# A change to a kernel

A Trainium2 kernel in raw Bass. Each change is traced through the code before it is run; then its result is given, and at the end why.

## The inputs

From the reference program:

~~~python
D_MODEL = 1024
BATCH = 1
SEQ = 256
DEPTH = 2
N_A_LAYERS = (DEPTH + 1) // 2
N_B_LAYERS = DEPTH // 2
N_DENSE = (DEPTH + 1) // 2
N_MOE = DEPTH // 2
MLA_HEADS = 8
QK_NOPE = 128
QK_ROPE = 64
V_HEAD = 128
Q_LORA = 384
KV_LORA = 256
ROPE_THETA = 10000.0
Q_BLOCK = 128
SWA_HEADS = 16
SWA_KV_HEADS = 2
SWA_HEAD_DIM = 64
WINDOW = 128
BLOCK = 128
REL_BUCKETS = 32
REL_MAX_DIST = 128
D_FF = 2816
N_EXPERTS = 8
TOP_K = 2
D_FF_EXPERT = 3584
EPS = 1e-6
NEG_INF = -1e30
kernel_name = "yoco_mla_swa_sink_t5_moe_trunk"
_drawn_inputs = setup_inputs
def setup_inputs(seed: int = 0) -> dict:
    key = jax.random.key(seed)
    ks = iter(jax.random.split(key, 40))
    f32 = jnp.float32
    def w(shape, fan_in):
        return jax.random.normal(next(ks), shape, f32) * (fan_in ** -0.5)
    def gain(shape):
        return 1.0 + 0.1 * jax.random.normal(next(ks), shape, f32)
    def small(shape, s=0.02):
        return s * jax.random.normal(next(ks), shape, f32)
    x = jax.random.normal(next(ks), (BATCH, SEQ, D_MODEL), f32)
    offset = jax.random.randint(next(ks), (BATCH, 1), 0, 1024, dtype=jnp.int32)
    positions = (offset + jnp.arange(SEQ, dtype=jnp.int32)[None, :]).astype(jnp.int32)
    kvw = SWA_KV_HEADS * SWA_HEAD_DIM
    return {
        "x": x,
        "positions": positions,
        "mla_w_in": w((N_A_LAYERS, D_MODEL, Q_LORA + KV_LORA + QK_ROPE), D_MODEL),
        "mla_g_q": gain((N_A_LAYERS, Q_LORA)),
        "mla_g_kv": gain((N_A_LAYERS, KV_LORA)),
        "mla_w_uq": w((N_A_LAYERS, Q_LORA, MLA_HEADS * (QK_NOPE + QK_ROPE)), Q_LORA),
        "mla_w_ukv": w((N_A_LAYERS, KV_LORA, MLA_HEADS * (QK_NOPE + V_HEAD)), KV_LORA),
        "mla_w_o": w((N_A_LAYERS, MLA_HEADS * V_HEAD, D_MODEL), MLA_HEADS * V_HEAD),
        "kv_g": gain((D_MODEL,)),
        "kv_w": w((D_MODEL, 2 * kvw), D_MODEL),
        "kv_b": small((2 * kvw,)),
        "swa_w_q": w((N_B_LAYERS, D_MODEL, SWA_HEADS * SWA_HEAD_DIM), D_MODEL),
        "swa_b_q": small((N_B_LAYERS, SWA_HEADS * SWA_HEAD_DIM)),
        "swa_sinks": small((N_B_LAYERS, SWA_HEADS), 0.5),
        "swa_w_o": w((N_B_LAYERS, SWA_HEADS * SWA_HEAD_DIM, D_MODEL), SWA_HEADS * SWA_HEAD_DIM),
        "swa_b_o": small((N_B_LAYERS, D_MODEL)),
        "rel_bias": small((REL_BUCKETS, SWA_HEADS), 0.5),
        "g_attn": gain((DEPTH, D_MODEL)),
        "g_ffn": gain((DEPTH, D_MODEL)),
        "ffn_w_gate": w((N_DENSE, D_MODEL, D_FF), D_MODEL),
        "ffn_w_up": w((N_DENSE, D_MODEL, D_FF), D_MODEL),
        "ffn_w_down": w((N_DENSE, D_FF, D_MODEL), D_FF),
        "moe_w_router": w((N_MOE, D_MODEL, N_EXPERTS), D_MODEL),
        "moe_w_gate": w((N_MOE, N_EXPERTS, D_MODEL, D_FF_EXPERT), D_MODEL),
        "moe_w_up": w((N_MOE, N_EXPERTS, D_MODEL, D_FF_EXPERT), D_MODEL),
        "moe_w_down": w((N_MOE, N_EXPERTS, D_FF_EXPERT, D_MODEL), D_FF_EXPERT),
        "g_final": gain((D_MODEL,)),
    }
def setup_inputs(seed=0):
    import zlib
    import numpy as np
    out = dict(_drawn_inputs(seed))
    spreads = {}
    factors = {'swa_b_q': 5.837, 'swa_sinks': 7.107}
    for name, (base, spread) in spreads.items():
        noise = np.random.default_rng([zlib.crc32(name.encode()), seed]).standard_normal(out[name].shape)
        drawn = base * np.exp(spread * noise) if base else spread * noise
        out[name] = __import__('jax').numpy.asarray(drawn.astype(out[name].dtype))
    for name, factor in factors.items():
        out[name] = (out[name] * factor).astype(out[name].dtype)
    return out
~~~

## The kernel

This version passes the check below. Parts that the changes do not touch are left out, as marked.

~~~python
from contextlib import ExitStack
import numpy as np
import concourse.bass as bass
from concourse import mybir
ALU = mybir.AluOpType
# ... lines 6 to 11 stand in the diff
D = 1024
KD = D // P
S = 256
TT = S // P
# ... lines 16 to 21 left out
AH, KVH, HD = 16, 2, 64
G = AH // KVH
# ... lines 24 to 26 left out
DFF = 2816
FC = 512
FCH = (DFF + FC - 1) // FC
# ... lines 30 to 37 stand in the diff
RING = 7
SLOT = 4096
C_ID, C_TRI, C_ONE, C_MLA, C_WIN, C_IOTA = 0, 128, 256, 384, 768, 1024
C_E8 = C_IOTA + SLOTS
# ... lines 42 to 44 left out
C_N = C_MH + TT
V_GA0, V_GF0, V_GA1, V_KVG, V_GQ, V_GKV, V_KVB, V_BQ = 0, 8, 16, 24, 32, 35, 37, 38
V_N = V_BQ + G
# ... lines 48 to 73 left out
class Semaphores:
    def __init__(self, sem):
# ... lines 76 to 90 left out
        self.act_chain = sem("act_chain")
# ... lines 92 to 98 left out
        self.xT_mm = sem("xT_mm")
        self.xT_ready = sem("xT_ready")
# ... lines 101 to 129 left out
        self.h_attn0 = sem("h_attn0")
        self.fgu_mm = sem("fgu_mm")
# ... lines 132 to 138 stand in the diff
        self.onehot_ready = sem("onehot_ready")
        self.bias_mm = sem("bias_mm")
# ... lines 141 to 165 left out
        self.counts_ready = sem("counts_ready")
# ... lines 167 to 172 stand in the diff
        self.y_ready_a = sem("y_ready_a")
        self.y_ready_v = sem("y_ready_v")
        self.y_last = sem("y_last")
# ... lines 176 to 184 left out
def build(nc, x, positions, w_in, g_q, g_kv, w_uq, w_ukv, w_o, kv_g, kv_w, kv_b, swa_w_q, swa_b_q,
# ... lines 186 to 193 stand in the diff
        ring = sb("ring", [P, RING, SLOT])
        h = sb("h", [P, TT, D])
        xn = sb("xn", [P, TT, D])
        xT = sb("xT", [P, KD, S])
        xT2 = sb("xT2", [P, KD, S])
        arena = sb("arena", [P, 12288])
        cst = sb("cst", [P, C_N])
        vecs = sb("vecs", [V_N, P])
        vecT = sb("vecT", [P, V_N])
# ... lines 203 to 211 left out
        slots = sb("slots", [P, TT, ITEMS_MAX + 1])
# ... lines 213 to 215 left out
        ident = cst[:, C_ID:C_ID + P]
        def gcol(base, k):
            return vecT[:, base + k:base + k + 1]
        used = [0]
        def carve(n, pattern=None, **dims):
            v = arena[:, used[0]:used[0] + n]
            used[0] += n
            return v.rearrange(pattern, **dims) if pattern else v
# ... lines 224 to 234 left out
        cosn = carve(TT * 2 * HALF, "p (t n) -> p t n", t=TT)
        ang = carve(6 * TT * HALF, "p (a t n) -> p a t n", a=6, t=TT)
        rtmp = carve(2 * MH * HALF, "p (a n) -> p a n", a=2)
        mstat = carve(MH * 8, "p (k n) -> p k n", k=MH)
# ... lines 239 to 251 stand in the diff
        posk = sb("posk", [P, 64])
        tabs_h = sb("tabs_h", [P, 2, 64])
        tabs = sb("tabs", [P, 64])
        used[0] = 0
        Q_BANK = (0, 5, 5, 5)
        sqT = carve(G * S, "p (k n) -> p k n", k=G)
# ... lines 258 to 265 stand in the diff
        used[0] = 0
        sel = carve(TT * SLOTS, "p (t n) -> p t n", t=TT)
        selg = carve(TT * SLOTS, "p (t n) -> p t n", t=TT)
        sgt = carve(TT * P, "p (t n) -> p t n", t=TT)
        xgT = carve(KD * SLOTS, "p (k n) -> p k n", k=KD)
        hh = carve(2 * FC, "p (a n) -> p a n", a=2)
        sg = carve(2 * FC, "p (a n) -> p a n", a=2)
        upl = carve(2 * FC, "p (a n) -> p a n", a=2)
        hhT = carve(2 * 4 * SLOTS, "p (a j n) -> p a j n", a=2, j=4)
        ysb = carve(D)
        grow = carve(D)
# ... lines 277 to 290 stand in the diff
        stream = [
            ("win_q", win[:, :, 0:QL], KD, QL, s.latq_mm, 2),
            ("win_kv", win[:, :, QL:QL + KVL + ROPE], KD, KVL + ROPE, s.latkv_mm, 2),
# ... lines 294 to 296 left out
            ("wo0", wo[:, :, 0:512], KD, 512, s.wo_mm, 4),
            ("wo1", wo[:, :, 512:1024], KD, 512, s.wo_mm, 4),
# ... lines 299 to 317 stand in the diff
            ("wq1", swq[:, 4:8, :], 4, D, s.sq_mm, 4),
            ("swo0", swo[:, :, 0:512], KD, 512, s.swo_mm, 4),
# ... lines 320 to 337 stand in the diff
        pieces += [("d", ECH - 2), ("d", ECH - 1)]
# ... lines 339 to 355 stand in the diff
            for t, landed in enumerate((s.x_loaded0, s.x_loaded1)):
                sp.dma_start(h[:, t, :], x[0, t * P:(t + 1) * P, :]).then_inc(landed, 16)
# ... lines 358 to 369 left out
            sp.dma_start(cst[:], consts).then_inc(s.consts_loaded, 16)
# ... lines 371 to 386 stand in the diff
                    else:
                        k0, c0 = pieces[m - RING]
                        sp.wait_ge(s.down_mm if k0 == "d" else s.gu_mm, i * ECH + (c0 + 2))
                    if kind == "d":
# ... lines 391 to 397 stand in the diff
            sp.wait_ge(s.counts_ready, 1)
            items = sp.value_load(n_items[0:1, 0:1], min_val=NE, max_val=ITEMS_MAX)
# ... lines 400 to 407 left out
        def _(pool):
# ... lines 409 to 450 left out
        def _(act):
# ... lines 452 to 477 left out
            for n in range(4):
                t, half = n // 2, n % 2
                act.wait_ge(s.ukv_v_mm, n + 1)
                act.copy(v_rows[:, t, half * 512:(half + 1) * 512], ps[:, n, :]).then_inc(s.v_ready, 1)
            for i in range(MH + 1):
# ... lines 483 to 489 left out
                if i >= 1:
                    act.wait_ge(s.pT_mm, i)
# ... lines 492 to 516 stand in the diff
            for t in range(TT):
                act.wait_ge(s.sv_mm, t + 1)
                act.copy(sv[:, t, :], ps[:, 7 if t == 0 else 5, 0:P]).then_inc(s.sv_ready, 1)
# ... lines 520 to 561 left out
            def silu_and_last(i, c, narrow):
                a = c % 2
                act.wait_ge(s.gu_mm, i * ECH + (c + 2))
                act.wait_ge(s.hh_ready, i * (2 * ECH) + (2 * max(c - 1, 0) + 1))
                if narrow:
                    act.activation(sg[0:NARROW, a, :], ps[0:NARROW, 2 * a, :], ACT.Silu).then_inc(s.sg_ready, 1)
# ... lines 568 to 576 stand in the diff
                m = NARROW if narrow else SLOTS
                act.copy(hhT[:, c % 2, :, 0:m], ps[:, 4, 0:4 * SLOTS].rearrange("p (j n) -> p j n", j=4)[:, :, 0:m]).then_inc(s.hhT_ready, 1)
            act.sem_inc(s.sg_ready, 1)
# ... lines 580 to 586 left out
            def act_item(i, narrow):
# ... lines 588 to 595 left out
                act.copy(xgT[:, 4:8, :].rearrange("p k n -> p (k n)"), ps[:, 3, 0:4 * SLOTS]).then_inc(s.xgT_ready_a, 1)
                hhT_evac(i, ECH - 1, narrow)
                act.wait_ge(s.down_mm, i * ECH + (ECH + 1))
# ... lines 599 to 606 stand in the diff
                with act.If(many > 0):
# ... lines 608 to 619 left out
        def _(pe):
# ... lines 621 to 744 left out
            out_product("wo", oT, 0, 1, s.wo_mm)
# ... lines 746 to 787 stand in the diff
                else:
                    pe.wait_ge(s.bias_ready, 2 * r)
                for j in range(2):
                    pe.matmul(ps[:, 7, j * 64:(j + 1) * 64], onehot[:, r % 2, j, P:S], tabs[:], start=True, stop=True)
# ... lines 792 to 819 stand in the diff
                if t == 1:
                    rows_to_T(2, 1, 0)
                pe.wait_ge(s.xT_ready, 10 + 4 * t)
# ... lines 823 to 914 left out
            def gather():
                for k in range(KD):
                    for t in range(TT):
# ... lines 918 to 934 stand in the diff
                piece_here(pe, i, "u", c)
# ... lines 936 to 938 left out
                if c != 1:
                    pe.wait_ge(s.hh_ready, i * (2 * ECH) + (2 * max(c - 1, 0) + 1))
                wg, wu = piece("g", c), piece("u", c)
                for k in range(KD):
                    if narrow:
                        lhs = xgT[:, k, 0:NARROW]
# ... lines 945 to 951 stand in the diff
                if j == 0:
                    pe.wait_ge(s.y_ready_a, i + 1)
                    pe.wait_ge(s.y_ready_v, i + 1)
# ... lines 955 to 969 left out
            def down(i, c, narrow):
# ... lines 971 to 976 left out
                for j in range(4):
                    if narrow:
                        lhs = hhT[:, c % 2, j, 0:NARROW]
                        first, last = c == 0 and j == 0, c == ECH - 1 and j == 3
# ... lines 981 to 988 stand in the diff
            pe.wait_ge(s.sel_ready, 3)
# ... lines 990 to 1018 left out
        def _(dve):
# ... lines 1020 to 1038 left out
            def evac_xT(n, t, off, dst, gain):
                dve.wait_ge(s.xT_mm, 2 * n + t + 1)
                for b in range(2):
                    src = ps[:, off + 2 * t + b, :].rearrange("p (k n) -> p k n", k=4)
                    o = dst[:, 4 * b:4 * b + 4, t * P:(t + 1) * P]
                    if gain is None:
                        dve.tensor_copy(o, src).then_inc(s.xT_ready, 1)
                    else:
                        g = vecT[:, gain + 4 * b:gain + 4 * b + 4].unsqueeze(2).to_broadcast([P, 4, P])
                        dve.tensor_tensor(o, src, g, ALU.mult).then_inc(s.xT_ready, 1)
# ... lines 1049 to 1143 left out
            dve.tensor_tensor(tabs[:].rearrange("p (k g v) -> p k v g", k=4, v=KVH), by_h[0], by_h[1], ALU.subtract).then_inc(s.delta_ready, 1)
            link(dve.tensor_copy(sinks[:].rearrange("p (g v) -> p v g", v=KVH), sinks_h[:].rearrange("p (v g) -> p v g", v=KVH)))
            def add_out(n, mm, done):
                t, half = n // 2, n % 2
# ... lines 1148 to 1161 stand in the diff
                for j in range(2):
                    dve.tensor_scalar(onehot[:, r % 2, j, :], posq[:], posk[:, 2 * r + j:2 * r + j + 1], None, ALU.is_ge).then_inc(s.onehot_ready, 1)
            def bias_out(r):
                dve.wait_ge(s.bias_mm, r + 1)
                for dst, c0, nk, m in ((bias1, 0, 4, C_WIN), (bias0, 128, 2, C_WIN + P)):
                    src = ps[:, 7, c0:c0 + nk * 32].rearrange("p (j k h) -> p j k h", j=2, k=nk)
# ... lines 1168 to 1208 stand in the diff
            def swa_scores(q):
# ... lines 1210 to 1302 left out
            def add_rows(i, j):
                t, half = j // 2, j % 2
# ... lines 1305 to 1307 left out
            def dve_item(i, narrow):
# ... lines 1309 to 1312 left out
                for t in range(TT):
                    dve.tensor_scalar(sel[:, t, :], iota, slots[:, t, bass.ds(i + 1, 1)], None, ALU.is_equal).then_inc(s.sel_ready, 1)
                for c in range(ECH):
                    a = c % 2
                    dve.wait_ge(s.sg_ready, i * (4 * ECH) + (4 * c + 5))
                    dve.wait_ge(s.tr_mm, i * ECH + (max(c - 1, 0) + 1))
# ... lines 1319 to 1326 stand in the diff
                dve.tensor_copy(xgT[:, 0:4, :].rearrange("p k n -> p (k n)"), ps[:, 2, 0:4 * SLOTS]).then_inc(s.xgT_ready_v, 1)
                dve.wait_ge(s.down_mm, i * ECH + (ECH + 1))
# ... lines 1329 to 1336 stand in the diff
                    dve_item(i, False)
# ... lines 1338 to 1346 left out
def kernel(**inputs):
# ... lines 1348 to 1351 left out
    for name in _INS:
        a = np.ascontiguousarray(inputs[name])
        arrays["in_" + name] = a
        args.append(nc.dram_tensor("in_" + name, a.shape, mybir.dt.from_np(a.dtype), kind="ExternalInput").ap())
    arrays["consts"] = constants()
    args.append(nc.dram_tensor("consts", (P, C_N), F32, kind="ExternalInput").ap())
    args.append(nc.dram_tensor("out_0", (1, S, D), F32, kind="ExternalOutput").ap())
# ... lines 1359 to 1361 left out
~~~

## The check

Each version is built for the chip and then run in the instruction-level simulator with its race detector on. The run must end, and the outputs must be finite and agree with the reference within bounds. A version can fail by a data race, a semaphore race, a deadlock, NaN or inf, wrong values, a read of memory that it has not written, or a refusal by the build. The simulator fills memory that was never written with NaN and refuses most reads of bytes that still belong to an earlier tile.

## Change 1, to the kernel above

~~~diff
--- before.py
+++ after.py
@@ -6,6 +6,7 @@
 ACT = mybir.ActivationFunctionType
 AX = mybir.AxisListType
 F32 = mybir.dt.float32
+F32R = mybir.dt.float32r
 I32 = mybir.dt.int32
 U32 = mybir.dt.uint32
 P = 128
@@ -30,8 +31,8 @@
 NE, DFE = 8, 3584
 ECH = DFE // FC
 SLOTS = 96
-SG_N = SLOTS // 32
 NARROW = 64
+REST = SLOTS - NARROW
 SWEEPS = -(-S // SLOTS)
 ITEMS_MAX = NE * SWEEPS
 LASTQ = 256
@@ -132,7 +133,12 @@
         self.fsg_ready = sem("fsg_ready")
         self.fhh_ready = sem("fhh_ready")
         self.ftr_mm = sem("ftr_mm")
-        self.fhhT_ready = sem("fhhT_ready")
+        self.fhhT_hi_ready = sem("fhhT_hi_ready")
+        self.fhhT_lo_ready = sem("fhhT_lo_ready")
+        self.whi_ready = sem("whi_ready")
+        self.wlo_ready = sem("wlo_ready")
+        self.xg_ready = sem("xg_ready")
+        self.xhi_ready = sem("xhi_ready")
         self.fdown_mm = sem("fdown_mm")
         self.fh_added = sem("fh_added")
         self.delta_ready = sem("delta_ready")
@@ -167,6 +173,7 @@
         self.gu_mm = sem("gu_mm")
         self.sg_ready = sem("sg_ready")
         self.hh_ready = sem("hh_ready")
+        self.hh_first = sem("hh_first")
         self.tr_mm = sem("tr_mm")
         self.hhT_ready = sem("hhT_ready")
         self.down_mm = sem("down_mm")
@@ -186,8 +193,13 @@
           swa_sinks, swa_w_o, swa_b_o, rel_bias, g_attn, g_ffn, f_gate, f_up, f_down, w_router,
           e_gate, e_up, e_down, g_final, consts, out):
     with ExitStack() as ctx:
+        at = {}
         def sb(name, shape, dt=F32):
-            return ctx.enter_context(nc.sbuf_tensor(name, shape, dt))
+            t = ctx.enter_context(nc.sbuf_tensor(name, shape, dt))
+            at[name] = nc.sbuf_base - 4 * int(np.prod(shape[1:]))
+            return t
+        def over(name, shape, under, columns):
+            return nc.alloc_sbuf_tensor_at(name, shape, F32R, offset=at[under] + 4 * columns)
         ps = ctx.enter_context(nc.psum_tensor("ps", [P, 8, 512], F32))
         s = Semaphores(lambda name: ctx.enter_context(nc.semaphore(name)))
         slot_landed = [s.slot0, s.slot1, s.slot2, s.slot3, s.slot4, s.slot5, s.slot6]
@@ -239,13 +251,20 @@
         kT = xn[:].rearrange("p t n -> p (t n)").rearrange("p (k n) -> p k n", k=MH)
         v_rows = xT[:].rearrange("p k n -> p (k n)").rearrange("p (t n) -> p t n", t=TT)
         oT = xT2
-        used[0] = 0
-        fhhT = carve(2 * 4 * S, "p (a j n) -> p a j n", a=2, j=4)
+        used[0] = 2 * 6 * S
+        fhhT_hi = over("fhhT_hi", [P, 6, S], "arena", 0)
+        fhhT_lo = over("fhhT_lo", [P, 6, S], "arena", 6 * S)
+        xT_hi = over("xT_hi", [P, KD, S], "xT", 0)
+        xT_lo = over("xT_lo", [P, KD, S], "xT2", 0)
+        w_hi = over("w_hi", [P, 2, SLOT // 2], "ring", 5 * SLOT)
+        w_lo = over("w_lo", [P, 2, SLOT // 2], "ring", 6 * SLOT)
         fhh = carve(2 * FC, "p (a n) -> p a n", a=2)
         fsg = carve(2 * FC, "p (a n) -> p a n", a=2)
+        BIAS0 = used[0]
         bias0 = carve(AH * P, "p (k n) -> p k n", k=AH)
         bias1 = carve(AH * S, "p (k n) -> p k n", k=AH)
         onehot = carve(2 * 2 * S, "p (a j n) -> p a j n", a=2, j=2)
+        assert used[0] <= 12288
         posq_i = sb("posq_i", [P, S], I32)
         posq = sb("posq", [P, S])
         posk_i = sb("posk_i", [P, 64], I32)
@@ -258,8 +277,8 @@
         skT = carve(S)
         sv = carve(TT * P, "p (t n) -> p t n", t=TT)
         spT = carve(2 * 3 * P, "p (k n) -> p k n", k=2)
-        assert used[0] <= 4096
-        used[0] = 4096 + AH * 3 * P
+        assert used[0] <= BIAS0
+        used[0] = BIAS0 + AH * 3 * P
         sstat = carve(8 * 2 * AH, "p (a b n) -> p a b n", a=8, b=2)
         soT = xT2
         bo_row = xn[:, 0, :]
@@ -277,14 +296,8 @@
         gfin = carve(D)
         assert used[0] <= 12288
         BIAS_ROUNDS = S // 8
-        def bias_rounds(u):
-            return range(min(4 * max(u - 1, 0), BIAS_ROUNDS), min(4 * u, BIAS_ROUNDS))
         def rows_of(w):
             return w.rearrange("(k p) n -> p k n", p=P)
-        def slot_view(n, k):
-            sl = (n + RING_OFF) % RING
-            return lambda cols: ring[:, sl, 0:k * cols].rearrange("p (k n) -> p k n", k=k)
-        RING_OFF = 5
         win, wuq, wukv, wo = (rows_of(w[0]) for w in (w_in, w_uq, w_ukv, w_o))
         fg, fu, fd = (rows_of(w[0]) for w in (f_gate, f_up, f_down))
         kvw, swq, swo = rows_of(kv_w), rows_of(swa_w_q[0]), rows_of(swa_w_o[0])
@@ -299,19 +312,46 @@
         ]
         def f_cols(c):
             return min(FC, DFF - c * FC)
-        def ffn_gu(c):
-            n = f_cols(c)
-            return [("fg%d" % c, fg[:, :, c * FC:c * FC + n], KD, n, s.fgu_mm, 2 * c + 2),
-                    ("fu%d" % c, fu[:, :, c * FC:c * FC + n], KD, n, s.fgu_mm, 2 * c + 2)]
-        downs = [(c, t, half) for c in range(FCH - 2) for t in range(TT) for half in range(2)]
-        downs += [(c, t, half) for t in range(TT) for c in (FCH - 2, FCH - 1) for half in range(2)]
-        def ffn_d(c):
-            last = max(n for n, d in enumerate(downs) if d[0] == c)
-            return [("fd%d" % c, fd[:, 4 * c:4 * c + f_cols(c) // P, :], f_cols(c) // P, D, s.fdown_mm, last + 1)]
-        stream += ffn_gu(0)
-        for c in range(1, FCH):
-            stream += ffn_gu(c) + ffn_d(c - 1)
-        stream += ffn_d(FCH - 1)
+        units = []
+        for c in range(FCH):
+            nk = SLOT // 2 // f_cols(c)
+            for kind in "gu":
+                units += [(kind, c, k0, nk, f_cols(c)) for k0 in range(0, KD, nk)]
+            if c >= 1:
+                units += [("d", c - 1, half, f_cols(c - 1) // P, 512) for half in range(2)]
+        units.append(("d", FCH - 1, 0, f_cols(FCH - 1) // P, D))
+        NU = len(units)
+        def units_of(kind, c):
+            return [q for q, u in enumerate(units) if u[0] == kind and u[1] == c]
+        downs = [(c, t, half, units_of("d", c)[half]) for c in range(FCH - 1) for half in range(2) for t in range(TT)]
+        downs += [(FCH - 1, t, half, NU - 1) for t in range(TT) for half in range(2)]
+        def used_up(q):
+            if units[q][0] == "d":
+                return s.fdown_mm, 1 + max(n for n, d in enumerate(downs) if d[3] == q)
+            return s.fgu_mm, sum(1 for u in units[:q + 1] if u[0] != "d")
+        rows_T_after = {(0, 0): units_of("g", 1)[0], (0, 1): units_of("g", 1)[1]}
+        for c in range(1, FCH - 1):
+            rows_T_after[(c, 0)] = units_of("d", c - 1)[1]
+            rows_T_after[(c, 1)] = units_of("g", c + 1)[0]
+        for t in range(TT):
+            rows_T_after[(FCH - 1, t)] = units_of("d", FCH - 2)[0]
+        def rows_T_of(q):
+            return [ct for ct in rows_T_after if rows_T_after[ct] == q]
+        BIAS_UNIT0 = 1
+        assert BIAS_UNIT0 + BIAS_ROUNDS <= NU
+        def bias_round_of(q):
+            return q - BIAS_UNIT0 if 0 <= q - BIAS_UNIT0 < BIAS_ROUNDS else None
+        def ffn_piece(kind, c):
+            name, n, last = "f%s%d" % (kind, c), f_cols(c), units_of(kind, c)[-1]
+            if kind == "d":
+                return (name, fd[:, 4 * c:4 * c + n // P, :], n // P, D, s.wlo_ready, last + 1)
+            return (name, (fg if kind == "g" else fu)[:, :, c * FC:c * FC + n], KD, n, s.wlo_ready, last + 1)
+        FFN0 = len(stream)
+        for c in range(FCH):
+            stream += [ffn_piece("g", c), ffn_piece("u", c)]
+            if c >= 1:
+                stream.append(ffn_piece("d", c - 1))
+        stream.append(ffn_piece("d", FCH - 1))
         stream += [
             ("kvw", kvw, KD, 256, s.sv_mm, 2),
             ("wq0", swq[:, 0:4, :], 4, D, s.sq_mm, 4),
@@ -320,18 +360,25 @@
             ("swo1", swo[:, :, 512:1024], KD, 512, s.swo_mm, 4),
         ]
         DENSE = len(stream)
-        assert (DENSE + RING_OFF) % RING == 0
         where = {t[0]: n for n, t in enumerate(stream)}
-        def fills(n):
-            v = n + RING_OFF
-            return v // RING + (1 if v % RING >= RING_OFF else 0)
+        slot_of = [5, 6] + [n % 5 for n in range(DENSE - 2)]
+        fill_of = [sum(1 for m in range(n + 1) if slot_of[m] == slot_of[n]) for n in range(DENSE)]
+        expert_slots = [5, 6] + [slot_of[n] for n in range(DENSE - 5, DENSE)]
+        assert sorted(expert_slots) == list(range(RING))
+        def earlier_fill(n, slot):
+            return max([m for m in range(n) if slot_of[m] == slot], default=None)
         def w_of(name):
             n = where[name]
             _, _, k, cols, _, _ = stream[n]
-            return slot_view(n, k)(cols)
+            return ring[:, slot_of[n], 0:k * cols].rearrange("p (k n) -> p k n", k=k)
         def weights_here(eng, name):
             n = where[name]
-            eng.wait_ge(slot_landed[(n + RING_OFF) % RING], 16 * fills(n))
+            eng.wait_ge(slot_landed[slot_of[n]], 16 * fill_of[n])
+        def unit_of_weights(q):
+            kind, c, k0, nk, cols = units[q]
+            w = w_of("f%s%d" % (kind, c))
+            w = w[:, :, k0 * cols:(k0 + 1) * cols] if kind == "d" else w[:, k0:k0 + nk, :]
+            return [w] + [v[:, q % 2, 0:nk * cols].rearrange("p (k n) -> p k n", k=nk) for v in (w_hi, w_lo)]
         pieces = [("g", 0), ("u", 0), ("g", 1), ("u", 1)]
         for c in range(2, ECH):
             pieces += [("g", c), ("u", c), ("d", c - 2)]
@@ -339,17 +386,31 @@
         NP = len(pieces)
         assert NP % RING == 0
         ppos = {p_: m for m, p_ in enumerate(pieces)}
-        base_fill = (DENSE + RING_OFF) // RING
+        dense_fills = [slot_of.count(sl) for sl in range(RING)]
         def piece_here(eng, i, kind, c):
             m = ppos[(kind, c)]
-            extra = 1 if m % RING >= RING_OFF else 0
-            eng.wait_ge(slot_landed[m % RING], i * (16 * NP // RING) + 16 * (base_fill + m // RING + extra))
+            sl = expert_slots[m % RING]
+            eng.wait_ge(slot_landed[sl], i * (16 * NP // RING) + 16 * (dense_fills[sl] + m // RING + 1))
         def piece(kind, c):
-            sl = ppos[(kind, c)] % RING
+            sl = expert_slots[ppos[(kind, c)] % RING]
             return ring[:, sl, :].rearrange("p (k n) -> p k n", k=4 if kind == "d" else KD)
         eg = e_gate[0].rearrange("e (k p) f -> p e k f", p=P)
         eu = e_up[0].rearrange("e (k p) f -> p e k f", p=P)
         ed = e_down[0].rearrange("e (k p) n -> p e k n", p=P)
+        def x_gained(t, b):
+            v = (fsg if t == 0 else fhh)[:, b, :]
+            return v.rearrange("p (k n) -> p k n", k=4)
+        def hidden_T_place(part, c, t):
+            j0 = 0 if c < FCH - 1 else 4
+            return part[:, j0:j0 + f_cols(c) // P, t * P:(t + 1) * P]
+        def hidden_T_rows(part, c):
+            j0 = 0 if c < FCH - 1 else 4
+            return part[:, j0:j0 + f_cols(c) // P, :]
+        def hidden_T_bank(c, t):
+            c0 = 0 if c < FCH - 1 else t * f_cols(c)
+            return ps[:, 4, c0:c0 + f_cols(c)].rearrange("p (j n) -> p j n", n=P)
+        def both_or(c, t):
+            return 2 * FCH if c == FCH - 1 else 2 * c + t + 1
         block = ctx.enter_context(nc.Block())
         @block.sync
         def _(sp):
@@ -371,16 +432,16 @@
             for dst, src in loads:
                 sp.dma_start(dst, src, allow_slow_non_contiguous=dst.dtype == I32).then_inc(s.smalls_loaded, 16)
             for n, (name, src, k, cols, _, _) in enumerate(stream):
-                if n >= RING:
-                    sp.wait_ge(stream[n - RING][4], stream[n - RING][5])
-                sl = (n + RING_OFF) % RING
-                sp.dma_start(slot_view(n, k)(cols), src).then_inc(slot_landed[sl], 16)
+                old = earlier_fill(n, slot_of[n])
+                if old is not None:
+                    sp.wait_ge(stream[old][4], stream[old][5])
+                sp.dma_start(w_of(name), src).then_inc(slot_landed[slot_of[n]], 16)
             def load_item(i, expert, first):
                 for m, (kind, c) in enumerate(pieces):
                     if m < RING:
                         if first:
-                            old = stream[DENSE - RING + m]
-                            sp.wait_ge(old[4], old[5])
+                            old = earlier_fill(DENSE, expert_slots[m])
+                            sp.wait_ge(*(stream[old][4:6] if m >= 2 else used_up(NU - 1)))
                         else:
                             k0, c0 = pieces[m - RING + NP]
                             sp.wait_ge(s.down_mm if k0 == "d" else s.gu_mm, i * ECH + (c0 + 2 - ECH))
@@ -391,7 +452,7 @@
                         src = ed[:, expert, 4 * c:4 * c + 4, :]
                     else:
                         src = (eg if kind == "g" else eu)[:, expert, :, c * FC:(c + 1) * FC]
-                    sp.dma_start(piece(kind, c), src).then_inc(slot_landed[m % RING], 16)
+                    sp.dma_start(piece(kind, c), src).then_inc(slot_landed[expert_slots[m % RING]], 16)
             load_item(0, 0, True)
             with sp.Fori(1, NE) as i:
                 load_item(i, i, False)
@@ -492,25 +553,38 @@
                     if i >= 3:
                         act.wait_ge(s.pv_mm, i - 2)
                     act.copy(pT[:, (i - 1) % 2, :], ps[:, 4 + (i - 1) % 2, 0:3 * P]).then_inc(s.pT_ready, 1)
+            def w_hi_part(q):
+                w, hi, _ = unit_of_weights(q)
+                weights_here(act, "f%s%d" % units[q][:2])
+                if q >= 2:
+                    act.wait_ge(*used_up(q - 2))
+                act.copy(hi, w).then_inc(s.whi_ready, 1)
+            w_hi_part(0)
+            w_hi_part(1)
             for t in range(TT):
                 act.wait_ge(s.h_attn0, 2 * t + 2)
                 squares(t)
-            for u in range(2 * FCH + 1):
-                if u < 2 * FCH:
-                    n = f_cols(u // 2)
-                    act.wait_ge(s.fgu_mm, u + 1)
-                    if u >= 2:
-                        act.wait_ge(s.fhh_ready, u - 1)
-                    act.activation(fsg[:, u % 2, 0:n], ps[:, 2 * (u % 2), 0:n], ACT.Silu).then_inc(s.fsg_ready, 1)
-                if u >= 1:
-                    c, t, n = (u - 1) // 2, (u - 1) % 2, f_cols((u - 1) // 2)
-                    act.wait_ge(s.ftr_mm, u)
-                    if c >= 2:
-                        act.wait_ge(s.fdown_mm, 4 * (c - 1))
-                    act.copy(fhhT[:, c % 2, 0:n // P, t * P:(t + 1) * P],
-                             ps[:, 4, 0:n].rearrange("p (j n) -> p j n", n=P)).then_inc(s.fhhT_ready, 1)
-            for t in range(TT):
-                act.wait_ge(s.fh_added, 4 * FCH - 4 * (TT - 1 - t))
+                for b in range(2):
+                    act.wait_ge(s.xg_ready, 2 * t + b + 1)
+                    act.copy(xT_hi[:, 4 * b:4 * b + 4, t * P:(t + 1) * P], x_gained(t, b)).then_inc(s.xhi_ready, 1)
+            for q in range(2, NU + 2):
+                if q < NU:
+                    w_hi_part(q)
+                kind, c = units[q - 2][:2]
+                if kind == "g" and q - 2 == units_of("g", c)[-1]:
+                    n = f_cols(c)
+                    act.wait_ge(*used_up(q - 2))
+                    if c >= 1:
+                        act.wait_ge(s.fhh_ready, 2 * c)
+                    for t in range(TT):
+                        act.activation(fsg[:, t, 0:n], ps[:, 2 * t, 0:n], ACT.Silu).then_inc(s.fsg_ready, 1)
+                for c, t in rows_T_of(q - 2):
+                    act.wait_ge(s.ftr_mm, both_or(c, t))
+                    if 1 <= c < FCH - 1:
+                        act.wait_ge(*used_up(units_of("d", c - 1)[-1]))
+                    act.copy(hidden_T_place(fhhT_hi, c, t), hidden_T_bank(c, t)).then_inc(s.fhhT_hi_ready, 1)
+            for t in range(TT):
+                act.wait_ge(s.fh_added, 4 * FCH - 2 * (TT - 1 - t))
                 squares(t)
             act.wait_ge(s.kT_mm, 2)
             act.activation(skT, ps[:, 4, 0:S], ACT.Identity, bias=gcol(V_KVB, 0)).then_inc(s.kT_ready, 1)
@@ -568,9 +642,8 @@
                     act.copy(upl[0:NARROW, a, :], ps[64:64 + NARROW, 2 * a + 1, :]).then_inc(s.sg_ready, 3)
                     return
                 act.activation(sg[0:SLOTS, a, :], ps[0:SLOTS, 2 * a, :], ACT.Silu).then_inc(s.sg_ready, 1)
-                for g in range(SG_N):
-                    src = ps[96:128, 2 * a + g // 2, (g % 2) * LASTQ:(g % 2 + 1) * LASTQ]
-                    act.copy(upl[32 * g:32 * g + 32, a, 0:LASTQ], src).then_inc(s.sg_ready, 1)
+                act.copy(upl[0:NARROW, a, LASTQ:FC], ps[64:64 + NARROW, 2 * a + 1, 0:LASTQ]).then_inc(s.sg_ready, 1)
+                act.copy(upl[NARROW:SLOTS, a, :], ps[SLOTS:P, 2 * a, :]).then_inc(s.sg_ready, 2)
             def hhT_evac(i, c, narrow):
                 act.wait_ge(s.tr_mm, i * ECH + (c + 2))
                 act.wait_ge(s.down_mm, i * ECH + (max(c - 1, 0) + 1))
@@ -599,8 +672,7 @@
                 if narrow:
                     act.copy(ysb[0:NARROW, 0:512], ps[0:NARROW, 5, :]).then_inc(s.y_ready_a, 1)
                     return
-                for g in range(2):
-                    act.copy(ysb[32 * g:32 * g + 32, 768:1024], ps[96:128, 5, g * LASTQ:(g + 1) * LASTQ]).then_inc(s.act_chain, 1)
+                act.copy(ysb[NARROW:SLOTS, 512:1024], ps[SLOTS:P, 5, :]).then_inc(s.act_chain, 1)
                 act.copy(ysb[0:SLOTS, 0:512], ps[0:SLOTS, 5, :]).then_inc(s.y_ready_a, 1)
             with act.Fori(0, items) as i:
                 many = act.value_load(wide[0:1, bass.ds(i, 1)], min_val=0, max_val=1)
@@ -746,42 +818,64 @@
             out_product("wo", oT, 1, 0, s.wo_mm)
             rows_to_T(1, 0, 4)
             out_product("wo", oT, 1, 1, s.wo_mm)
-            def ffn_products(c, t):
-                u, n = 2 * c + t, f_cols(c)
-                if c == 0:
-                    pe.wait_ge(s.xT_ready, 6 + 2 * t)
-                weights_here(pe, "fg%d" % c)
-                weights_here(pe, "fu%d" % c)
-                if u >= 2:
-                    pe.wait_ge(s.fhh_ready, u - 1)
-                rounds = list(bias_rounds(u))
-                for b, name in ((0, "fg%d" % c), (1, "fu%d" % c)):
-                    w = w_of(name)
-                    for k in range(KD):
-                        mm = pe.matmul(ps[:, 2 * t + b, 0:n], xT[:, k, t * P:(t + 1) * P], w[:, k, :], start=(k == 0), stop=(k == KD - 1))
-                        if k % 4 == 2 and rounds:
-                            bias_round(rounds.pop(0))
+            def ffn_passes(out, lhs, rhs_hi, rhs_lo, nk, first, last, t):
+                c = slice(t * P, (t + 1) * P)
+                for k in range(nk):
+                    pe.matmul(out, lhs[0][:, k, c], rhs_hi[:, k, :], start=(first and k == 0), stop=False)
+                    pe.matmul(out, lhs[1][:, k, c], rhs_hi[:, k, :], start=False, stop=False)
+                yield
+                for k in range(nk):
+                    mm = pe.matmul(out, lhs[0][:, k, c], rhs_lo[:, k, :], start=False, stop=(last and k == nk - 1))
+                yield mm
+            def gu_passes(q, t):
+                kind, c, k0, nk, cols = units[q]
+                _, hi, lo = unit_of_weights(q)
+                x = [v[:, k0:k0 + nk, :] for v in (xT_hi, xT_lo)]
+                return ffn_passes(ps[:, 2 * t + (kind == "u"), 0:cols], x, hi, lo, nk, k0 == 0, k0 + nk == KD, t)
+            def gu_unit(q):
+                kind, c, k0, _, _ = units[q]
+                if k0 == 0 and c >= 1:
+                    pe.wait_ge(*((s.fsg_ready, 2 * c) if kind == "g" else (s.fhh_ready, 2 * c)))
+                pe.wait_ge(s.whi_ready, q + 1)
+                passes = [gu_passes(q, t) for t in range(TT)]
+                for p_ in passes:
+                    next(p_)
+                bias_round(bias_round_of(q))
+                pe.wait_ge(s.wlo_ready, q + 1)
+                for p_ in passes:
+                    mm = next(p_)
                 mm.then_inc(s.fgu_mm, 1)
+            def d_unit(q):
+                c, nk = units[q][1], units[q][3]
+                _, hi, lo = unit_of_weights(q)
+                hid = [hidden_T_rows(v, c) for v in (fhhT_hi, fhhT_lo)]
+                pe.wait_ge(s.whi_ready, q + 1)
+                for n, (_, t, half, qd) in enumerate(downs):
+                    if qd != q:
+                        continue
+                    pe.wait_ge(s.fhhT_hi_ready, 2 * c + t + 1)
+                    pe.wait_ge(s.fhhT_lo_ready, 2 * c + t + 1)
+                    if n >= 2:
+                        pe.wait_ge(s.fh_added, n - 1)
+                    h0 = half * 512 if c == FCH - 1 else 0
+                    p_ = ffn_passes(ps[:, 5 + n % 2, :], hid, hi[:, :, h0:h0 + 512], lo[:, :, h0:h0 + 512], nk, True, True, t)
+                    next(p_)
+                    if n == 0 or downs[n - 1][3] != q:
+                        bias_round(bias_round_of(q))
+                        pe.wait_ge(s.wlo_ready, q + 1)
+                    next(p_).then_inc(s.fdown_mm, 1)
             def ffn_T(c, t):
-                u = 2 * c + t
-                pe.wait_ge(s.fhh_ready, u + 1)
-                if u >= 1:
-                    pe.wait_ge(s.fhhT_ready, u)
+                pe.wait_ge(s.fhh_ready, 2 * c + t + 1)
+                if (c, t) not in ((0, 0), (FCH - 1, 1)):
+                    pe.wait_ge(s.fhhT_hi_ready, 2 * c + t)
+                    pe.wait_ge(s.fhhT_lo_ready, 2 * c + t)
+                bank = hidden_T_bank(c, t)
                 for j in range(f_cols(c) // P):
-                    mm = pe.transpose(ps[:, 4, j * P:(j + 1) * P], fhh[:, t, j * P:(j + 1) * P], ident)
+                    mm = pe.transpose(bank[:, j, :], fhh[:, t, j * P:(j + 1) * P], ident)
                 mm.then_inc(s.ftr_mm, 1)
-            def ffn_down(n):
-                c, t, half = downs[n]
-                weights_here(pe, "fd%d" % c)
-                w, nj = w_of("fd%d" % c), f_cols(c) // P
-                pe.wait_ge(s.fhhT_ready, 2 * c + t + 1)
-                if n >= 2:
-                    pe.wait_ge(s.fh_added, n - 1)
-                for j in range(nj):
-                    mm = pe.matmul(ps[:, 5 + n % 2, :], fhhT[:, c % 2, j, t * P:(t + 1) * P], w[:, j, half * 512:(half + 1) * 512],
-                                   start=(j == 0), stop=(j == nj - 1))
-                mm.then_inc(s.fdown_mm, 1)
             def bias_round(r):
+                if r is None:
+                    return
                 pe.wait_ge(s.onehot_ready, 4 * r // 2 + 2)
                 if r == 0:
                     pe.wait_ge(s.delta_ready, 1)
@@ -792,28 +886,26 @@
                     mm = pe.matmul(ps[:, 7, 128 + j * 32:128 + (j + 1) * 32], onehot[0:64, r % 2, j, 0:P], tabs[0:64, 0:32],
                                    start=True, stop=True)
                 mm.then_inc(s.bias_mm, 1)
-            for c in range(FCH):
-                ffn_products(c, 0)
-                if c == 0:
+            pe.wait_ge(s.xT_ready, 6)
+            pe.wait_ge(s.whi_ready, 2)
+            pe.wait_ge(s.wlo_ready, 2)
+            for t in range(TT):
+                if t == 1:
                     rows_to_T(1, 1, 4)
-                if c >= 1:
-                    ffn_T(c - 1, 1)
-                ffn_products(c, 1)
-                ffn_T(c, 0)
-                if 1 <= c < FCH - 1:
-                    for n in range(4 * (c - 1), 4 * c):
-                        ffn_down(n)
-            n0 = 4 * (FCH - 2)
-            for n in range(n0, n0 + 4):
-                ffn_down(n)
-            ffn_T(FCH - 1, 1)
-            ffn_down(n0 + 4)
-            ffn_down(n0 + 5)
+                    pe.wait_ge(s.xT_ready, 8)
+                for q in range(2):
+                    p_ = gu_passes(q, t)
+                    next(p_)
+                    mm = next(p_)
+                    if t == 1:
+                        mm.then_inc(s.fgu_mm, 1)
+            bias_round(bias_round_of(1))
+            for q in range(2, NU):
+                (d_unit if units[q][0] == "d" else gu_unit)(q)
+                for c, t in rows_T_of(q):
+                    ffn_T(c, t)
             rows_to_T(2, 0, 0)
-            ffn_down(n0 + 6)
-            ffn_down(n0 + 7)
             weights_here(pe, "kvw")
-            pe.wait_ge(s.fhhT_ready, 2 * FCH)
             pe.wait_ge(s.biasrows_loaded, 16 * 8)
             w = w_of("kvw")
             for t in range(TT):
@@ -918,17 +1010,13 @@
                         mm = pe.matmul(ps[:, 2 + k // 4, (k % 4) * SLOTS:(k % 4 + 1) * SLOTS], xn[:, t, k * P:(k + 1) * P], sel[:, t, :],
                                        start=(t == 0), stop=(t == TT - 1))
                 mm.then_inc(s.gath_mm, 1)
-            def grouped(bank, stationary, streams, first, last):
-                for g in range(SG_N):
-                    lhs = stationary[:, 32 * g:32 * g + 32]
-                    for b, rhs in enumerate(streams[:-1]):
-                        pe.matmul(ps[32 * g:32 * g + 32, bank + b, 0:rhs.shape[1]], lhs, rhs, start=first, stop=last,
-                                  skip_group_check=True)
-                for g in range(SG_N):
-                    mm = pe.matmul(ps[96:128, bank + g // 2, (g % 2) * LASTQ:(g % 2 + 1) * LASTQ],
-                                   stationary[:, 32 * g:32 * g + 32], streams[-1], start=(first and g % 2 == 0), stop=last,
-                                   skip_group_check=True)
-                return mm
+            def wide_step(bank, slots, left, right, first, last):
+                lo, hi = slots[:, 0:NARROW], slots[:, NARROW:SLOTS]
+                pe.matmul(ps[0:NARROW, bank, :], lo, left, start=first, stop=last)
+                pe.matmul(ps[NARROW:SLOTS, bank, :], hi, left, start=first, stop=last)
+                pe.matmul(ps[SLOTS:P, bank, :], hi, right, start=first, stop=last)
+                pe.matmul(ps[0:NARROW, bank + 1, 0:LASTQ], lo, right[:, 0:LASTQ], start=first, stop=last)
+                return pe.matmul(ps[64:64 + NARROW, bank + 1, 0:LASTQ], lo, right[:, LASTQ:2 * LASTQ], start=first, stop=last)
             def products(i, c, narrow):
                 a = c % 2
                 piece_here(pe, i, "g", c)
@@ -945,7 +1033,7 @@
                         pe.matmul(ps[0:NARROW, 2 * a, :], lhs, wg[:, k, :], start=(k == 0), stop=(k == KD - 1))
                         mm = pe.matmul(ps[64:64 + NARROW, 2 * a + 1, :], lhs, wu[:, k, :], start=(k == 0), stop=(k == KD - 1))
                         continue
-                    mm = grouped(2 * a, xgT[:, k, :], [wg[:, k, :], wu[:, k, 0:LASTQ], wu[:, k, LASTQ:FC]], k == 0, k == KD - 1)
+                    mm = wide_step(2 * a, xgT[:, k, :], wg[:, k, :], wu[:, k, :], k == 0, k == KD - 1)
                 mm.then_inc(s.gu_mm, 1)
             def scatter(i, j):
                 t, half = j // 2, j % 2
@@ -981,8 +1069,8 @@
                         pe.matmul(ps[0:NARROW, 5, :], lhs, w[:, j, 0:512], start=first, stop=last)
                         mm = pe.matmul(ps[64:64 + NARROW, 6, :], lhs, w[:, j, 512:1024], start=first, stop=last)
                         continue
-                    mm = grouped(5, hhT[:, c % 2, j, :], [w[:, j, 0:512], w[:, j, 512:768], w[:, j, 768:1024]],
-                                 c == 0 and j == 0, c == ECH - 1 and j == 3)
+                    mm = wide_step(5, hhT[:, c % 2, j, :], w[:, j, 0:512], w[:, j, 512:1024],
+                                   c == 0 and j == 0, c == ECH - 1 and j == 3)
                 mm.then_inc(s.down_mm, 1)
             for q in (s.gu_mm, s.tr_mm, s.down_mm, s.gath_mm, s.sgt_mm, s.scat_mm):
                 pe.sem_inc(q, 1)
@@ -1148,14 +1236,34 @@
                 dve.wait_ge(mm, n + 1)
                 hv = h[:, t, half * 512:(half + 1) * 512]
                 dve.tensor_tensor(hv, hv, ps[:, n, :], ALU.add).then_inc(done, 1)
+            def w_lo_part(q):
+                w, hi, lo = unit_of_weights(q)
+                weights_here(dve, "f%s%d" % units[q][:2])
+                dve.wait_ge(s.whi_ready, q + 1)
+                if q >= 2:
+                    dve.wait_ge(*used_up(q - 2))
+                dve.tensor_tensor(lo, w, hi.bitcast(F32), ALU.subtract).then_inc(s.wlo_ready, 1)
+            def evac_xT_split(t):
+                dve.wait_ge(s.xT_mm, 2 + t + 1)
+                for b in range(2):
+                    src = ps[:, 4 + 2 * t + b, :].rearrange("p (k n) -> p k n", k=4)
+                    g = vecT[:, V_GF0 + 4 * b:V_GF0 + 4 * b + 4].unsqueeze(2).to_broadcast([P, 4, P])
+                    dve.tensor_tensor(x_gained(t, b), src, g, ALU.mult).then_inc(s.xg_ready, 1)
+                for b in range(2):
+                    part = (slice(None), slice(4 * b, 4 * b + 4), slice(t * P, (t + 1) * P))
+                    dve.wait_ge(s.xg_ready, 2 * t + b + 1)
+                    dve.wait_ge(s.xhi_ready, 2 * t + b + 1)
+                    dve.tensor_tensor(xT_lo[part], x_gained(t, b), xT_hi[part].bitcast(F32), ALU.subtract).then_inc(s.xT_ready, 1)
+            w_lo_part(0)
+            w_lo_part(1)
             add_out(0, s.wo_mm, s.h_attn0)
             add_out(1, s.wo_mm, s.h_attn0)
             norm_rows(0)
             add_out(2, s.wo_mm, s.h_attn0)
-            evac_xT(1, 0, 4, xT, V_GF0)
+            evac_xT_split(0)
             add_out(3, s.wo_mm, s.h_attn0)
             norm_rows(1)
-            evac_xT(1, 1, 4, xT, V_GF0)
+            evac_xT_split(1)
             def onehots(r):
                 if r >= 2:
                     dve.wait_ge(s.bias_mm, r - 1)
@@ -1168,41 +1276,51 @@
                     mask = cst[:, m:m + nk * 64].rearrange("p (k j) -> p j k", k=nk)[:, 2 * r:2 * r + 2, :]
                     o = dst.rearrange("p h (k j) -> p j k h", k=nk)[:, 2 * r:2 * r + 2]
                     dve.tensor_tensor(o, src, mask.unsqueeze(3).to_broadcast([P, 2, nk, AH]), ALU.add).then_inc(s.bias_ready, 1)
-            def ffn_hidden(u):
-                n = f_cols(u // 2)
-                dve.wait_ge(s.fsg_ready, u + 1)
-                if u >= 2:
-                    dve.wait_ge(s.ftr_mm, u - 1)
-                dve.tensor_tensor(fhh[:, u % 2, 0:n], fsg[:, u % 2, 0:n], ps[:, 2 * (u % 2) + 1, 0:n], ALU.mult).then_inc(s.fhh_ready, 1)
+            def ffn_hidden(c, t):
+                n = f_cols(c)
+                dve.wait_ge(s.fsg_ready, 2 * c + t + 1)
+                if c >= 1:
+                    dve.wait_ge(s.ftr_mm, 2 * (c - 1) + t + 1)
+                dve.tensor_tensor(fhh[:, t, 0:n], fsg[:, t, 0:n], ps[:, 2 * t + 1, 0:n], ALU.mult).then_inc(s.fhh_ready, 1)
+            def hidden_T_lo(c, t):
+                dve.wait_ge(s.fhhT_hi_ready, both_or(c, t))
+                dve.tensor_tensor(hidden_T_place(fhhT_lo, c, t), hidden_T_bank(c, t),
+                                  hidden_T_place(fhhT_hi, c, t).bitcast(F32), ALU.subtract).then_inc(s.fhhT_lo_ready, 1)
             def ffn_add(n):
-                c, t, half = downs[n]
+                c, t, half, _ = downs[n]
                 dve.wait_ge(s.fdown_mm, n + 1)
                 hv = h[:, t, half * 512:(half + 1) * 512]
-                before = [m for m in range(n) if downs[m][1:] == (t, half)]
+                before = [m for m in range(n) if downs[m][1:3] == (t, half)]
                 if before:
                     dve.wait_ge(s.fh_added, before[-1] + 1)
                 dve.tensor_tensor(hv, hv, ps[:, 5 + n % 2, :], ALU.add).then_inc(s.fh_added, 1)
-            onehots(0)
-            for u in range(2 * FCH):
-                c = u // 2
-                for r in bias_rounds(u):
-                    if r + 1 < BIAS_ROUNDS:
-                        onehots(r + 1)
-                    bias_out(r)
-                ffn_hidden(u)
-                if u % 2 == 1 and 1 <= c < FCH - 1:
-                    for n in range(4 * (c - 1), 4 * c):
+            for q in range(1, NU):
+                if q >= 2:
+                    w_lo_part(q)
+                if bias_round_of(q) is not None:
+                    onehots(bias_round_of(q))
+                if q >= 2:
+                    kind, c = units[q - 2][:2]
+                    if kind == "u" and q - 2 == units_of("u", c)[-1]:
+                        dve.wait_ge(*used_up(q - 2))
+                        for t in range(TT):
+                            ffn_hidden(c, t)
+                    for c, t in rows_T_of(q - 2):
+                        hidden_T_lo(c, t)
+                if bias_round_of(q - 1) is not None:
+                    bias_out(bias_round_of(q - 1))
+                for n, d in enumerate(downs):
+                    if d[3] == q - 1:
                         ffn_add(n)
-            n0 = 4 * (FCH - 2)
-            for n in range(n0, n0 + 4):
-                ffn_add(n)
+            bias_out(bias_round_of(NU - 1))
+            n0 = 4 * (FCH - 1)
+            ffn_add(n0)
+            ffn_add(n0 + 1)
             norm_rows(0)
-            ffn_add(n0 + 4)
-            ffn_add(n0 + 5)
+            ffn_add(n0 + 2)
+            ffn_add(n0 + 3)
             evac_xT(2, 0, 0, xT2, V_KVG)
             evac_xT(2, 0, 0, xT, V_GA1)
-            ffn_add(n0 + 6)
-            ffn_add(n0 + 7)
             norm_rows(1)
             evac_xT(2, 1, 0, xT2, V_KVG)
             evac_xT(2, 1, 0, xT, V_GA1)
@@ -1319,8 +1437,9 @@
                     if narrow:
                         dve.tensor_tensor(hh[0:NARROW, a, :], sg[0:NARROW, a, :], upl[0:NARROW, a, :], ALU.mult).then_inc(s.hh_ready, 2)
                     else:
-                        dve.tensor_tensor(hh[0:SLOTS, a, 0:LASTQ], sg[0:SLOTS, a, 0:LASTQ], ps[0:SLOTS, 2 * a + 1, 0:LASTQ], ALU.mult).then_inc(s.hh_ready, 1)
-                        dve.tensor_tensor(hh[0:SLOTS, a, LASTQ:FC], sg[0:SLOTS, a, LASTQ:FC], upl[0:SLOTS, a, 0:LASTQ], ALU.mult).then_inc(s.hh_ready, 1)
+                        dve.tensor_tensor(hh[0:NARROW, a, 0:LASTQ], sg[0:NARROW, a, 0:LASTQ], ps[0:NARROW, 2 * a + 1, 0:LASTQ], ALU.mult).then_inc(s.hh_first, 1)
+                        dve.tensor_tensor(hh[0:NARROW, a, LASTQ:FC], sg[0:NARROW, a, LASTQ:FC], upl[0:NARROW, a, LASTQ:FC], ALU.mult).then_inc(s.hh_ready, 1)
+                        dve.tensor_tensor(hh[NARROW:SLOTS, a, :], sg[NARROW:SLOTS, a, :], upl[NARROW:SLOTS, a, :], ALU.mult).then_inc(s.hh_ready, 1)
                     if c < 4:
                         add_rows(i, c)
                 dve.wait_ge(s.gath_mm, i + 3)
@@ -1329,8 +1448,8 @@
                 if narrow:
                     dve.tensor_copy(ysb[0:NARROW, 512:1024], ps[64:64 + NARROW, 6, :]).then_inc(s.y_ready_v, 1)
                 else:
-                    dve.tensor_copy(ysb[64:96, 768:1024], ps[96:128, 6, 0:LASTQ]).then_inc(s.y_last, 1)
-                    dve.tensor_copy(ysb[0:SLOTS, 512:768], ps[0:SLOTS, 6, 0:LASTQ]).then_inc(s.y_ready_v, 1)
+                    dve.tensor_copy(ysb[0:NARROW, 512:768], ps[0:NARROW, 6, 0:LASTQ]).then_inc(s.y_last, 1)
+                    dve.tensor_copy(ysb[0:NARROW, 768:1024], ps[64:64 + NARROW, 6, 0:LASTQ]).then_inc(s.y_ready_v, 1)
             with dve.Fori(0, items) as i:
                 many = dve.value_load(wide[0:1, bass.ds(i, 1)], min_val=0, max_val=1)
                 with dve.If(many > 0):
~~~

### Trace

1. Hunks in order.
 - Adds F32R and REST, drops SG_N.
 - Semaphores: `fhhT_ready` splits into hi and lo; `whi_ready`, `wlo_ready`, `xg_ready`, `xhi_ready` and `hh_first` are new.
 - `over` aliases F32R tensors on arena, xT, xT2 and ring slots 5 and 6.
 - The arena is recarved and the FFN cut into `units`.
 - Ring slots become 5, 6, then mod 5; `expert_slots` follows.
 - SP waits are renumbered.
 - ACT gets `w_hi_part`, `xT_hi`, Silu per chunk and hi evacuation. Expert copies change to `upl` and `ysb`.
 - PE gets three-pass products, new T points and `wide_step`.
 - DVE gets lo parts, the rescheduled bias and the expert `hh` and `ysb` forms.

2. Space. `used[0]` starts at 3072; fhh ends at 4096, fsg at 5120 = BIAS0, bias0 at 7168, bias1 at 11264, onehot at 12288, so the assert holds exactly. fhhT_hi is 0..1536 and fhhT_lo 1536..3072. sstat starts at 11264, over onehot, and is used after the FFN. The named buffers before arena have sizes that are multiples of 32 bytes, so `nc.sbuf_base - 4 * prod` gives their starts. No new SBUF is taken beyond aliases.

3. Units. FCH = 6, the last chunk 256 wide. g0: 0,1; u0: 2,3; g1: 4,5; u1: 6,7; d0: 8,9; g2: 10,11; d1: 14,15; d2: 20,21; g4: 22,23; d3: 26,27; g5: 28; u5: 29; d4: 30,31; d5: 32. NU = 33 and 1 + 32 <= 33. Each unit fills 2048 columns of half a slot. `downs` has 20 + 4 = 24 entries.

4. Ring. Seven entries precede the FFN, eighteen are FFN, five follow: DENSE = 30. Slots 5 and 6 are filled once, by win_q and win_kv. fg0 (n=7) takes slot 0 and kvw (n=25) slot 3. `expert_slots` = 5,6,3,4,0,1,2, a permutation. `piece_here` waits for dense fills + m//7 + 1, and 21 pieces give three fills per slot per item. An FFN piece is released on `wlo_ready` last+1; `w_lo_part` waits `whi_ready` q+1, so both readers are done. Expert pieces 0 and 1 wait for `fdown_mm` 24, after the last PE read of w_hi and w_lo.

5. Does w_hi overwrite win_q too early? ACT issues `w_hi_part(0)` after its attention loop, long after the latent products it depended on. Reuse later: `act.wait_ge(*used_up(q - 2))` follows PE reads, and PE waited `wlo_ready`, so DVE's read of hi is covered as well.

6. xT_lo lies on oT. `evac_xT_split(0)` writes columns 0..127 while `out_product("wo", oT, 1, 1...)` may run on columns 128..255. Token half 0 of oT was consumed by wo products 1 and 2, which `add_out(1)` waited for. Half 1 is written after `add_out(3)`. The body of `out_product` is left out; its argument order and `add_out` agree with this. xT_hi replaces v_rows where the old code already wrote xT.

7. x_gained. DVE writes fsg (t=0) and fhh (t=1), incrementing `xg_ready`; ACT copies and increments `xhi_ready`; DVE waits on both, then writes lo and increments `xT_ready` to 6, then 8. PE waits 6, and 8 before t=1. Silu overwrites fsg only after `fgu_mm` 2, behind `xT_ready` 8. Banks 0 and 2 were read by `add_out(0)` and `add_out(2)`; bank 3 by `add_out(3)` before 8; bank 7 evacuated before `bias_round(0)`.

8. First trips. Units 0 and 1 are split into t=0 and t=1: bank 0 starts at k0=0 and closes at k0=4; bank 2 likewise. Increments come only from t=1, giving `fgu_mm` 1 and 2. ACT at q=3 runs Silu after 2. Unit 4 waits `fsg_ready` 2. DVE at q=5 runs hidden(0) after `fgu_mm` 4; PE after unit 4 waits `fhh_ready` 1. Unit 6 waits `fhh_ready` 2. No cycle.

9. Bias. PE unit q runs round q-1, waiting `onehot_ready` 2(q-1)+2 and `bias_ready` 2(q-1). DVE iteration q supplies onehots(q-1), then bias_out(q-2), which needs only PE unit q-1. Before that it needs `used_up(q-2)` and transposes following unit q-2. It all points backwards. onehots(r) waits `bias_mm` r-1, freeing its half.

10. Bank 4. (0,1) after unit 5 waits hi 1 and lo 1; DVE gives lo at q=6, needing ftr 1 from after unit 4. Thus ACT and DVE never read bank 4 together with a PE write. Middle: (1,0) after unit 9 waits hi and lo 2; ACT at q=11 waits `used_up(9)` = fdown 4 before replacing rows 0..3. Last chunk: (5,0) waits 10, (5,1) waits nothing new, as both halves use separate columns and `both_or` makes readers wait for 12. DVE waits hi 12, after both ACT reads.

11. The last trips for deadlock. PE after unit 30 waits `fhh_ready` 12; DVE at q=31 waits `used_up(29)`, then makes it, before bias_out(29). Unit 31 n=18 waits `fh_added` 17, from q=31. Unit 32 waits hi and lo 12 from q=32. n=20 waits 19; bias_out(31) waits for the round issued after n=20's first pass; adds 20 and 21 follow; n=22 waits 21. ACT squares wait 22 and 24, matching the new order of adds. It drains.

12. The removed `fhhT_ready` wait before kvw: unit 32 already waited 12 for both parts. sv uses banks 7 and 5 after `xT_ready` 10 and 14, which follow bias_out(31) and the adds on DVE's queue. xT2 is refilled after `xT_mm`, behind all units.

13. Numerics and operands. hi is an F32R write, lo = value - hi read as F32, both used as F32R in hi·hi, lo·hi and hi·lo. Only lo·lo is dropped. The Trainium skill does not give float32r's width; the residual form keeps the error second order. The DVE subtraction with bank 4 has one PSUM input, as VectorE requires.

14. Expert `wide_step`. Bank b: rows 0..63 left for slots 0..63, rows 64..95 left for 64..95, rows 96..127 right for 64..95. Bank b+1: rows 0..63 right 0..255, rows 64..127 right 256..511. Does one start clear another's bits? The Trainium skill's PSUM page clears per bank and 32-row quadrant; these are disjoint quadrants, so every start is its own.

15. Readers. `upl[0:64, 256:512]` comes from rows 64..127; `upl[64:96]` from rows 96..127. DVE uses ps for 0..255 of rows 0..63 and upl elsewhere. Sums stay 4 for `sg_ready`, 2 for `hh_ready`. `hh_first` has no printed waiter; its write precedes two others on VectorE, a strict FIFO queue by the skill's TensorE page, and the printed `y_last` follows the same form. ysb: rows 64..95 columns 512..1023 from ACT, rows 0..63 from DVE; 96 x 1024 is covered.

16. Weighing. No fault was traced. The riskiest access is xT_lo over oT while wo still runs, closed by the wait of `add_out(1)` for half 0 and `add_out(3)` for half 1. Remaining doubt is the handling of F32R aliases and of group checks without the skip flag. The forecast is a pass.

Verdict before the run: it passes the check (chance of passing: 80 in 100).

### Result

The version passed the check.

## Why change 1 passed

A near version failed with a data race:

~~~text
PsumBankConflict: PSUM bank conflict (core 0): Activation READ(ps) and the earlier PE WRITE(ps) both use PSUM bank 4, partitions 0-31, and nothing orders them: the earlier instruction is PE instruction #1213 and engine Activation is only synchronized with PE instructions through #1211.
Prior Instruction I-2765 :  PE Matmult out=[dt.float32@ps_set+2432:[[4096, 128], [1, 128]]] in=[dt.float32@cst_set:[[1163, 128], [1, 128]], dt.float32@arena_set+3712:[[12288, 128], [1, 128]]] start_tensor_calc=True stop_tensor_calc=True is_transpose=True tile_size=(128, 128) tile_position=(0, 0)  update:S[ftr_mm]++1
[cut]
~~~

From that version to this one:

~~~diff
--- before.py
+++ after.py
@@ -410,4 +410,6 @@
             c0 = 0 if c < FCH - 1 else t * f_cols(c)
             return ps[:, 4, c0:c0 + f_cols(c)].rearrange("p (j n) -> p j n", n=P)
+        def both_or(c, t):
+            return 2 * FCH if c == FCH - 1 else 2 * c + t + 1
         block = ctx.enter_context(nc.Block())
         @block.sync
@@ -578,5 +580,5 @@
                         act.activation(fsg[:, t, 0:n], ps[:, 2 * t, 0:n], ACT.Silu).then_inc(s.fsg_ready, 1)
                 for c, t in rows_T_of(q - 2):
-                    act.wait_ge(s.ftr_mm, 2 * c + t + 1)
+                    act.wait_ge(s.ftr_mm, both_or(c, t))
                     if 1 <= c < FCH - 1:
                         act.wait_ge(*used_up(units_of("d", c - 1)[-1]))
@@ -1282,5 +1284,5 @@
                 dve.tensor_tensor(fhh[:, t, 0:n], fsg[:, t, 0:n], ps[:, 2 * t + 1, 0:n], ALU.mult).then_inc(s.fhh_ready, 1)
             def hidden_T_lo(c, t):
-                dve.wait_ge(s.fhhT_hi_ready, 2 * c + t + 1)
+                dve.wait_ge(s.fhhT_hi_ready, both_or(c, t))
                 dve.tensor_tensor(hidden_T_place(fhhT_lo, c, t), hidden_T_bank(c, t),
                                   hidden_T_place(fhhT_hi, c, t).bitcast(F32), ALU.subtract).then_inc(s.fhhT_lo_ready, 1)
~~~

The last hidden chunk is the weak place. `hidden_T_bank` puts both token halves of chunk 5 in PSUM bank 4, 256 columns each. `ffn_T` lets (5, 1) skip the waits on `fhhT_hi_ready` and `fhhT_lo_ready`, and both transposes follow unit 30. Nothing therefore holds PE's second half behind the readers of the first.

`both_or` holds the readers instead. For `FCH - 1` it returns 12, so ACT reads bank 4 only after both transposes. DVE waits for `fhhT_hi_ready` 12, so ACT's two reads are over before DVE's first. For earlier chunks it returns `2 * c + t + 1`, and there PE waits for the previous half to be evacuated.

The near version had ACT wait for `ftr_mm` 11 at (5, 0). Its message fits: PE output offset 2432 is 4 * 512 + 384 and input offset 3712 is `fhh` t = 1, j = 1, so #1213 is the last transpose of (5, 1), while ACT was synchronized only through #1211, likely the last of (5, 0). The columns were disjoint. The rule, in the message and in the Trainium skill's PSUM page, goes by bank and 32-partition quadrant. The old DVE wait of 11 likewise let DVE's first read meet ACT's second, a pair that the message does not name (not run alone).

The trace in hindsight. The forecast was right. Step 10 decided it: (5, 0) waits for 10, (5, 1) adds no evacuation wait, readers wait for `ftr_mm` 12, and DVE waits for hi 12. Of its two reasons only the `both_or` wait protects against the bank conflict; "separate columns" does not, as the near run shows. Step 16 nevertheless ranked `xT_lo` over `oT` as riskiest.

Step 5 rested on left-out lines for the latent products, and step 6 on the left-out body of `out_product`. Step 15 leaned on queue order for `hh_first`. The pass settles for the checker the doubts about F32R aliases, the missing skip flag and `hh_first`; it settles nothing about the chip.

To carry over. When two producers' outputs are packed into separate columns of one PSUM bank and the wait between them is dropped, check that every reader on another engine waits for the last producer, and that the two reading engines are ordered with each other.
